# A change to a kernel

A Trainium2 kernel in raw Bass. Each change is traced through the code before it is run; then its result is given, and at the end why.

## The inputs

From the reference program:

~~~python
D_MODEL = 1024
BATCH = 1
SEQ = 256
DEPTH = 1
D_MIX = D_MODEL
D_S5 = D_MIX // 2
S5_GROUP = 16
N_S5_GROUPS = D_S5 // S5_GROUP
S5_STATE = 64
D_GDN = D_MIX - D_S5
GDN_HEAD_DIM = 128
N_GDN_HEADS = D_GDN // GDN_HEAD_DIM
CONV_WIDTH = 4
CHUNK = 64
D_IN = D_S5 + 4 * D_GDN + 2 * N_GDN_HEADS
N_EXPERT_GROUPS = 4
EXPERTS_PER_GROUP = 8
N_EXPERTS = N_EXPERT_GROUPS * EXPERTS_PER_GROUP
TOP_K_IN_GROUP = 2
D_EXPERT = D_MODEL // 4
N_MOD = 6
EPS = 1e-6
DEPTH_2 = 4
N_MIXERS = 3
N_A = (DEPTH_2 + 2) // 3
N_B = (DEPTH_2 + 1) // 3
N_C = DEPTH_2 // 3
D_FF = 2816
NEG_INF = -1e30
HEADS_A = 16
HEAD_DIM_A = D_MODEL // HEADS_A
LEFT_CHUNKS = 8
BAND = (LEFT_CHUNKS + 1) * CHUNK
REL_CLIP = 128
GMLP_CHUNK = 128
D_GATE = D_MODEL
GMLP_GROUPS = 8
GMLP_GROUP_DIM = D_GATE // GMLP_GROUPS
HEADS_C = 8
HEAD_DIM_C = D_MODEL // (2 * HEADS_C)
Q_BLOCK = 128
_drawn_inputs = setup_inputs
def setup_inputs(seed=0):
    out = dict(first_inputs(seed))
    for name, value in second_inputs(seed + 1).items():
        if name != "x":
            out[name + "_2"] = value
    return out
def setup_inputs(seed=0):
    import zlib
    import numpy as np
    out = dict(_drawn_inputs(seed))
    spreads = {}
    factors = {'norm1_g': 3.311,
     'lam_re': 64.0,
     's5_b_re': 4.045,
     's5_b_im': 2.887,
     's5_c_re': 3.217,
     's5_c_im': 3.653,
     'b_glu': 41.285,
     'gdn_norm_g': 3.7,
     'b_ln_g_2': 3.595,
     'b_ln_b_2': 3.162,
     'c_lambda_2': 2.888,
     'norm2_g': 5.974}
    for name, (base, spread) in spreads.items():
        noise = np.random.default_rng([zlib.crc32(name.encode()), seed]).standard_normal(out[name].shape)
        drawn = base * np.exp(spread * noise) if base else spread * noise
        out[name] = jnp.asarray(drawn.astype(out[name].dtype))
    for name, factor in factors.items():
        out[name] = (out[name] * factor).astype(out[name].dtype)
    return out
~~~

## The kernel

This version passes the check below. Parts that the changes do not touch are left out, as marked.

~~~python
import math
from contextlib import ExitStack
import numpy as np
import concourse.bass as bass
from concourse import mybir
F32 = mybir.dt.float32
F32R = mybir.dt.float32r
I32 = mybir.dt.int32
ALU = mybir.AluOpType
ACT = mybir.ActivationFunctionType
AX = mybir.AxisListType.X
P = 128
D = 1024
T = 256
KD = D // P
# ... lines 16 to 18 left out
N_GROUPS = 4
PER_GROUP = 8
D_FF = 2816
HID = 256
FF_STEPS = D_FF // HID
# ... lines 24 to 35 left out
COLS = {}
def _cols(spec):
    at = 0
# ... lines 39 to 75 left out
        self.at = [0, 0, 0]
    def add(self, name, *counts):
        self.base[name] = tuple(self.at)
        self.at = [a + n for a, n in zip(self.at, counts)]
# ... lines 80 to 90 left out
PASSES = []
# ... lines 92 to 96 left out
N_PASS = len(PASSES)
N_BLOCKS = 5
SLABS = []
# ... lines 100 to 104 left out
SLAB_OF = {(e, part): i for i, (e, part, _, _) in enumerate(SLABS)}
N_SLABS = len(SLABS)
FF_PASSES = [(0, 0), (1, 0), (0, 1), (1, 1)] + [(i, t) for i in range(2, FF_STEPS - 2) for t in range(2)] \
    + [(i, t) for t in range(2) for i in (FF_STEPS - 2, FF_STEPS - 1)]
FF_N = len(FF_PASSES)
LAST0, LAST1 = FF_N - 3, FF_N - 1
# ... lines 111 to 116 stand in the diff
FF_SPLIT[2], FF_SPLIT[3] = [6], [7]
for _i in range(2, FF_STEPS - 2):
    FF_SPLIT[2 * _i] = [3 * _i + 2, 3 * _i + 3]
    FF_SPLIT[2 * _i + 1] = [3 * _i + 4]
FF_SPLIT[LAST0 - 2].append(3 * FF_STEPS - 3)
FF_SPLIT[LAST0 - 1] = [3 * FF_STEPS - 2, 3 * FF_STEPS - 4]
FF_SPLIT[LAST0] = [3 * FF_STEPS - 1]
# ... lines 124 to 126 left out
for _l in range(LAYERS):
    _body = [j for n in range(FF_N) for j in FF_SPLIT[n]]
# ... lines 129 to 165 left out
def build(nc, a, out):
    ctx = ExitStack()
    sems = {}
    def S(name):
        if name not in sems:
            sems[name] = ctx.enter_context(nc.semaphore(name))
        return sems[name]
    def sb(name, shape, dt=F32):
        return ctx.enter_context(nc.sbuf_tensor(name, shape, dt))
    with ctx:
        raw, raw_r = [], []
        for s in range(3):
            raw_at = (nc.sbuf_base + 31) // 32 * 32
            raw.append(sb(f"raw{s}", [P, 2048]))
            raw_r.append(nc.alloc_sbuf_tensor_at(f"raw{s}_r", [P, 2048], F32R, offset=raw_at))
        raw0_r, raw1_r, raw2_r = raw_r
        whi = [sb(f"whi{s}", [P, 2048], F32R) for s in range(3)]
        wlo = [sb(f"wlo{s}", [P, 2048], F32R) for s in range(2)]
        wlo2_at = (nc.sbuf_base + 31) // 32 * 32
        wlo.append(sb("wlo2", [P, 2048], F32R))
# ... lines 186 to 194 stand in the diff
        gain_row = sb("gain_row", [P, D])[:]
        scratch = sb("scratch", [P, 4096])
        junk = scratch[:, 0:1024]
        rows = scratch[:, 1024:3072].rearrange("p (s n) -> p s n", s=2)
        sil = scratch[:, 3072:3584]
        h_raw = scratch[:, 3584:4096]
        mats = sb("mats", [P, len(MATS), P])
        cols = sb("cols", [P, NCOLS])
        modc = sb("modc", [P, 4, KD])
        first = sb("first", [P, PER_GROUP + N_GROUPS + N_GROUPS * N_GROUPS])
        small = sb("small", [P, 640])
        half = sb("half", [P, 8])
# ... lines 207 to 221 left out
        psum = ctx.enter_context(nc.psum_tensor("psum", [P, 8, 512], F32))
        acc = psum[:, 0:4, :]
# ... lines 224 to 226 left out
        def col(name, k=0, n=1):
            at = COLS[name][0] + k
# ... lines 229 to 231 left out
        ident = mat("ident")
# ... lines 233 to 244 left out
        def split_hi(act, s, n):
# ... lines 246 to 248 left out
            act.activation(whi[s][:], raw[s][:], ACT.Copy).then_inc(hi_ready[s], 1)
        def split_lo(dve, s, n):
            dve.wait_ge(hi_ready[s], n + 1)
            dve.tensor_tensor(wlo[s][:], raw[s][:], whi[s][:].bitcast(F32), ALU.subtract).then_inc(lo_ready[s], 1)
        places = [(whi[s][:], raw_r[s][:], raw[s][:]) for s in range(3)] + [
            (wlo[0][:], wlo[2][:], wlo2_f[:]),
# ... lines 255 to 261 stand in the diff
        def slab_free(eng, s):
            name, j = STREAM[s]
            if name == "moe":
                e, part = SLABS[j][:2]
                last = max(n for n, p in enumerate(PASSES) if p[0] == e) + 1
            elif name in FFS:
                part = j % 3
                last = pass_no(FFS.index(name), FF_PASSES.index((j // 3, 1))) + 1
# ... lines 270 to 273 left out
            eng.wait_ge(S(("half_used", "pass_gu", "pass_down")[part]), last)
        split_count = [0, 0]
        def slab_hi(act, name, j):
            s = AT[name, j]
            assert s == split_count[0]
            split_count[0] += 1
            hi, _, loaded = place_of(s)
            act.wait_ge(slab_loaded[PLACE[s]], 32 * (USE[s] + 1))
            act.activation(hi, loaded, ACT.Copy).then_inc(S("slab_hi"), 1)
        def slab_lo(dve, name, j):
            s = AT[name, j]
            assert s == split_count[1]
            split_count[1] += 1
            hi, lo, loaded = place_of(s)
            dve.wait_ge(S("slab_hi"), s + 1)
            dve.tensor_tensor(lo, loaded, hi.bitcast(F32), ALU.subtract).then_inc(S("slab_lo"), 1)
        def head_of(name):
            return FF_HEAD if name in FFS else (0, 1, 2, 3)
        def slab_ready(pe, name, j):
            pe.wait_ge(S("slab_lo"), AT[name, j] + 1)
        def slab_views(s, k):
            return (whi[s][:].rearrange("p (k n) -> p k n", k=k), wlo[s][:].rearrange("p (k n) -> p k n", k=k))
        def three(pe, out_ap, lhs, rhs, first, last):
            pe.matmul(out_ap, lhs[0], rhs[0], start=first, stop=False)
            pe.matmul(out_ap, lhs[0], rhs[1], start=False, stop=False)
            return pe.matmul(out_ap, lhs[1], rhs[0], start=False, stop=last)
        def proj_t(pe, views, bank, act0=None, act_k=KD, m0=0):
            hi, lo = views
            for m in range(2):
                for k in range(act_k):
                    if act0 is not None and m == 0 and k % 2 == 0:
                        pe.wait_ge(S("act_lo"), act0 + 2 + k // 2 + 1)
# ... lines 306 to 317 left out
        def proj_n(pe, views, out_of, first_done=None, act0=None, part_of=quarter_of, tiles=(0, 1)):
            hi, lo = views
            for t in tiles:
                for k in range(KD):
                    if act0 is not None and part_of(t, k):
                        pe.wait_ge(S("act_lo"), act0 + part_of(t, k))
# ... lines 324 to 403 left out
        def turn_hi_act(act, n, t):
            for h in range(2):
                act.wait_ge(S("transposed"), 2 * N_PIECES + 4 * (n - 2) + 2 * t + h + 1)
                act.activation(turn_part(act_hi, t, h), th_view(psum[:, 2 * t + h, :]), ACT.Copy).then_inc(S("act_hi"), 1)
        def turn_lo_dve(dve, n, t):
            for h in range(2):
                dve.wait_ge(S("act_hi"), act_before(turn_act_index(n)) + 2 * t + h + 1)
                dve.tensor_tensor(turn_part(act_lo, t, h), th_view(psum[:, 2 * t + h, :]), turn_part(act_hi, t, h).bitcast(F32), ALU.subtract)\
                   .then_inc(S("act_lo"), 1)
# ... lines 413 to 432 left out
        def pre_dve(dve):
            for q, piece in enumerate(PIECES):
                dve.wait_ge(S("act_hi"), q + 1)
                dve.tensor_tensor(act_piece(act_lo, piece), act_piece(act_f, piece), act_piece(act_hi, piece).bitcast(F32), ALU.subtract)\
                   .then_inc(S("act_lo"), 1)
        def pre_mod_act(act, n, n_act, n_f, scales, shifts):
# ... lines 439 to 448 left out
            for q, piece in enumerate(PIECES):
# ... lines 450 to 453 left out
                act.activation(act_piece(act_hi, piece), act_piece(act_f, piece), ACT.Copy).then_inc(S("act_hi"), 1)
# ... lines 455 to 462 left out
        def split_dve(dve, n_act):
            for q in range(4):
                dve.wait_ge(S("act_hi"), act_before(n_act) + q + 1)
                dve.tensor_tensor(act_lo[:, 2 * q:2 * q + 2, :], act_f[:, 2 * q:2 * q + 2, :],
                                  act_hi[:, 2 * q:2 * q + 2, :].bitcast(F32), ALU.subtract).then_inc(S("act_lo"), 1)
        def split_act(act, n_act, n_f):
            for q in range(4):
                act.wait_ge(S("act_f"), 8 * n_f + 2 * q + 2)
                act.activation(act_hi[:, 2 * q:2 * q + 2, :], act_f[:, 2 * q:2 * q + 2, :], ACT.Copy)\
                   .then_inc(S("act_hi"), 1)
# ... lines 473 to 489 left out
        def y_wait(eng, n, t, h):
            l, part = divmod(n, 3)
            if part == 1 and t:
                eng.wait_ge(S("mix_used"), mix_uses(l, n_mix(l) + 2 * h + 1))
            elif part == 1:
                eng.wait_ge(S("y_ready"), 2 + 2 * n + h + 1)
            elif h:
                eng.wait_ge(S("pass_down"), pass_no(2 * l + part // 2, LAST1 if t else LAST0) + 1)
            else:
                eng.wait_ge(S("y_ready"), 2 + 2 * n + t + 1)
# ... lines 500 to 517 left out
        def post_gain(dve, n, t, h):
# ... lines 519 to 524 left out
            dve.tensor_tensor(xn(t)[:, hs], acc[:, 2 * t + h, :], rows[:, row % 2, hs], ALU.mult).then_inc(S("y_gained"), 1)
        def post_x(dve, n, t):
            dve.wait_ge(S("y_gained"), 2 * NT * n + 2 * t + 2)
            dve.wait_ge(S("post_rstd"), NT * n + t + 1)
            for h in range(2):
                hs = slice(h * HALF, (h + 1) * HALF)
# ... lines 531 to 534 left out
                post_pool(pool, n, 1.0 if n % 3 == 1 else 0.5, (t,))
                if n < 3 * LAYERS - 1:
                    pre_pool(pool, n + 3, (t,))
        lg = arena[:, 0:72].rearrange("p (t n) -> p t n", t=NT)
        sel4 = arena[:, 256:320].rearrange("p (t e g) -> p t e g", t=NT, e=PER_GROUP)
# ... lines 540 to 582 stand in the diff
        def ff_next(f):
            return f"mix{f // 2}" if f % 2 == 0 else FFS[f + 1] if f + 1 < len(FFS) else None
        def ff_pe(pe, f):
            for n in range(FF_N):
                ff_up(pe, f, n, 0)
                if n == 0 and f and f % 2 == 0:
                    ff_down(pe, f - 1, LAST1)
                elif n == LAST0 + 1:
                    ff_down(pe, f, LAST0)
                elif n not in (0, 2):
                    ff_turn(pe, f, n - 1)
                ff_up(pe, f, n, 1)
                if n == LAST1 and ff_next(f):
                    turn_pe(pe, ff_norm(f) + 1, 0)
                if n not in (0, 2, LAST0 + 1):
                    ff_down(pe, f, n - 1)
                if n in (1, LAST0, LAST1):
                    ff_turn(pe, f, n)
# ... lines 601 to 616 stand in the diff
            for j in FF_HEAD[2 + f % 2:]:
                slab_hi(act, name, j)
# ... lines 619 to 663 stand in the diff
            n_in, n_out = ff_norm(f), ff_norm(f) + 1
            if f % 2 == 0:
                for j in FF_HEAD[2:]:
                    slab_lo(dve, name, j)
                if f:
                    post_gain(dve, n_in - 3, 1, 0)
                    post_gain(dve, n_in - 3, 1, 1)
                    post_x(dve, n_in - 3, 1)
# ... lines 672 to 710 stand in the diff
            for j in which or range(2):
                if name:
                    split_hi(act, *slab_at(name, j))
        def head_dve(dve, name, *which):
# ... lines 715 to 729 left out
        def cols_pe(pe, name, n0, n1, evac0, act0):
            def one(i, s, act0=None):
                pe.wait_ge(lo_ready[s], i + (PLAN.base[name][s] + 1))
                pe.wait_ge(S("proj_evac"), i * 2 + (evac0 + s - 1))
                proj_t(pe, slab_views(s, KD), 4 + s, act0=act0).then_inc(slab_used[s], 1)
# ... lines 735 to 765 left out
        def wo_pe(pe, l):
            for t in range(NT):
                for j in range(4):
# ... lines 769 to 774 left out
                    elif j % 2:
                        last.then_inc(S("y_ready"), 1)
# ... lines 777 to 813 left out
        at = [64]
# ... lines 815 to 836 left out
        def ada_load(sp, j):
# ... lines 838 to 844 left out
            sp.dma_start(ada_tiles[b].rearrange("p (k n) -> p k n", k=KD), col_slab(a["w_ada"], 256 * j)).then_inc(S(f"ada_loaded{b}"), 16)
# ... lines 846 to 858 left out
        def ada_dve(dve, done, j):
            dve.wait_ge(S("ada_used"), j + 1)
            sem = S("proj_evac" if j < ADA_FIRST else "ada_evac")
            part, c = divmod(j, D // 256)
# ... lines 863 to 866 left out
            else:
                if part < 2:
                    dve.tensor_tensor(diag[:], ada_bank(j).rearrange("p (k n) -> p k n", k=2), rep(ident, 2), ALU.mult).then_inc(sem, 1)
                else:
                    r = slice(32 * c, 32 * c + 32)
                    picked = diag[r].rearrange("p t n -> p (t n)").rearrange("p (k i) -> p k i", k=KD)
                    dve.tensor_tensor(picked, ada_bank(j)[r].rearrange("p (i k) -> p k i", k=KD),
                                      ident[r, r].unsqueeze(1).to_broadcast([32, KD, 32]), ALU.mult).then_inc(sem, 1)
# ... lines 875 to 893 left out
        def s5_param_act(act):
            act.wait_ge(S("cols_loaded"), 16)
            act.activation(c_act, col("c", 0, KD), ACT.Silu).then_inc(S("s5_act"), 1)
            act.activation(step_s, col("log_step", 0, 16), ACT.Exp).then_inc(S("s5_act"), 1)
            act.wait_ge(S("s5_dve"), S5_DVE["s5_lr"][0])
            act.activation(rad_s, lr_s, ACT.Exp).then_inc(S("s5_act"), 1)
# ... lines 900 to 902 left out
        def s5_param_dve(dve, done):
# ... lines 904 to 921 left out
            for lv in range(1, 8):
# ... lines 923 to 926 left out
                dve.tensor_tensor(b_re, pw_a, pw_b, ALU.subtract).then_inc(S("s5_dve"), 1)
# ... lines 928 to 945 left out
        def table_part(eng, done, lv, im, at0, sem):
# ... lines 947 to 952 left out
            eng.tensor_tensor((e_im if im else e_re)[:, :, dst], m1, m2, ALU.add if im else ALU.subtract).then_inc(sem, 1)
# ... lines 954 to 972 left out
        def s5_c_dve(dve, done):
# ... lines 974 to 979 left out
            dve.scalar_tensor_tensor(cx_nim, cx_nim, -1.0, m1, ALU.mult, ALU.subtract).then_inc(S("s5_dve"), 1)
        def s5_carry_pool(pool, done):
            for gg in range(CS5):
                js = slice(gg, S5_TILES, 4)
# ... lines 984 to 989 left out
                pool.tensor_tensor(carry_im[:, js], carry_im[:, js], pw_b[:, js], ALU.add).then_inc(S("s5_pool"), 1)
# ... lines 991 to 1089 left out
        def s5_dve(dve, done):
            dve.wait_ge(S("s5_pool"), S5_POOL["table"][6])
            for g, (c, gg) in enumerate(S5_GROUPS):
# ... lines 1093 to 1097 left out
                js = slice(gg, S5_TILES, 4)
# ... lines 1099 to 1189 left out
        def gdn_pe(pe):
# ... lines 1191 to 1210 left out
            for bank, rhs in ((2, kb), (4, qn)):
                for e in range(TH):
                    ts = slice((e % 2) * P, (e % 2 + 1) * P)
# ... lines 1214 to 1284 left out
        def gdn_act(act):
            for i in range(3):
                act.wait_ge(S("convolved"), 2 * i + 2)
                act.activation(qkv[i], qkv[i], ACT.Silu).then_inc(S("qkv"), 1)
# ... lines 1289 to 1292 left out
            act.activation(e_s, e_s, ACT.Exp, scale=-1.0).then_inc(S("gdn_act"), 1)
            act.activation(bg_s, bg_s, ACT.Exp, scale=-1.0).then_inc(S("gdn_act"), 1)
            act.activation(ea_s, col("a_log", 0, TH), ACT.Exp).then_inc(S("gdn_act"), 1)
# ... lines 1296 to 1300 left out
            act.activation(eg, banks(4), ACT.Exp).then_inc(S("gdn_act"), 1)
            act.wait_ge(S("gc"), 1)
            act.activation(egc_s, gc_s, ACT.Exp).then_inc(S("gdn_act"), 1)
            act.wait_ge(S("tail"), 1)
            act.activation(tail_s, tail_s, ACT.Exp).then_inc(S("gdn_act"), 1)
            act.wait_ge(S("diff"), 1)
            act.activation(diff, diff, ACT.Exp).then_inc(S("gdn_act"), 1)
            head_act(act, "w_out")
            act.wait_ge(S("gdn_pe"), GDN_PE["kc"][0])
            act.activation(nkc, psum[:, 0, :], ACT.Copy, scale=-1.0).then_inc(S("gdn_act"), 1)
            act.wait_ge(S("gdn_pe"), GDN_PE["v_new"][0])
            act.activation(vn0, psum[:, 1, :], ACT.Copy).then_inc(S("gdn_act"), 1)
            act.wait_ge(S("gdn_pe"), GDN_PE["state"][0])
            act.activation(s1, psum[:, 6, :], ACT.Copy).then_inc(S("gdn_act"), 1)
            act.wait_ge(S("gdn_pe"), GDN_PE["v_new"][1])
            act.activation(vn1, psum[:, 7, :], ACT.Copy).then_inc(S("gdn_act"), 1)
            act.wait_ge(S("gdn_pe"), GDN_PE["gdn_o"][0])
            act.activation(o_sq, banks(2), ACT.Square).then_inc(S("gdn_act"), 1)
            act.activation(o_f, banks(2), ACT.Copy).then_inc(S("gdn_act"), 1)
            act.wait_ge(S("head_sums"), 2)
            act.activation(o_r, psum[:, 4, 0:TH], ACT.Sqrt, bias=eps_col, scale=1.0 / DK).then_inc(S("head_root"), 1)
        def gdn_dve(dve, done):
# ... lines 1323 to 1357 left out
            dve.tensor_tensor(tail_s, last_g, gc_s.rearrange("p (h t) -> p h t", h=HEADS)[:, :, 0], ALU.subtract).then_inc(S("tail"), 1)
# ... lines 1359 to 1380 left out
            for lv in range(LEVELS):
# ... lines 1382 to 1385 left out
                for hf in range(2):
                    if lv:
# ... lines 1388 to 1390 left out
                        dve.tensor_tensor(mt, mt, half_blocks(psum[:, 4 + hf, :], lv, 1), ALU.subtract).then_inc(S("inv_done"), 1)
# ... lines 1392 to 1412 left out
        gexp = tiny(NT * N_GROUPS)
        geq = tiny(NT * N_GROUPS)
        gmax, gden, wmax, m1, m2, pair_e, w1, w2 = (tiny(NT) for _ in range(8))
# ... lines 1416 to 1423 left out
        flat = [ap[:].rearrange("p k t -> p (k t)") for ap in (act_f, act_hi, act_lo)]
        def block_r(b, lo):
            base = block4_r[:] if b == 4 else blocks_r[:, 2048 * b:2048 * (b + 1)]
            return base[:, 1024 * lo:1024 * (lo + 1)]
        def block_part(b, lo, half):
            return block_r(b, lo)[:, half * 512:(half + 1) * 512]
        def mod_part(q, half):
            return flat[0][:, (q % 2) * 1024 + half * 512:(q % 2) * 1024 + (half + 1) * 512]
        def mask(t, b):
            return diag[:, t, :] if b == 4 else junk[:, t * 512 + b * P:t * 512 + (b + 1) * P]
# ... lines 1434 to 1440 stand in the diff
            return psum[:, 6 * t:6 * t + 2, :]
        moe_h, moe_sil = (lambda n: pair_of(h_raw, n)), (lambda n: pair_of(sil, n))
        def first_places(eng, r):
            for w in ((0,), (1,), (2,), (0, 2), (1,), (0, 1))[r]:
                eng.wait_ge(slab_used[w], PLAN.base["end"][w])
        def router_pe(pe):
            for t in range(NT):
                for k in range(KD):
                    for q, (pt, k0, nk, _) in enumerate(PIECES):
                        if (pt, k0) == (t, k):
                            pe.wait_ge(S("act_f"), 8 * 2 + sum(p[2] for p in PIECES[:q + 1]) // 2)
# ... lines 1452 to 1482 left out
        def gate_up_pe(pe, n, half):
            e, _, _, b, first_of, last_of = PASSES[n]
            s = SLAB_OF[e, half]
            hi, lo = (ap.rearrange("p (g k n) -> p k g n", g=2, k=4) for ap in place_of(s)[:2])
            if n == first_pass(b):
                pe.wait_ge(S("moe_block_lo"), 2 * Q_OF[b] + half + 1)
            if half == 0 and n >= 2:
                pe.wait_ge(S("pass_turned_lo"), n - 1)
            if first_of:
                pe.wait_ge(S("slab_lo"), s + 1)
# ... lines 1493 to 1497 left out
            last.then_inc(S("pass_gu" if half else "half_used"), 1)
        def turn_h_pe(pe, n):
            pe.wait_ge(S("pass_h"), n + 1)
            for j in range(2):
                last = pe.transpose(gate_up(n)[:, j * P:(j + 1) * P], moe_h(n)[:, j * P:(j + 1) * P], ident)
            last.then_inc(S("pass_turned"), 1)
        def down_pe(pe, n):
            e, _, _, b, first_of, _ = PASSES[n]
            s = SLAB_OF[e, 2]
            pe.wait_ge(S("pass_turned_lo"), n + 1)
            if first_of:
                pe.wait_ge(S("slab_lo"), s + 1)
# ... lines 1510 to 1514 left out
            hi, lo = (ap.rearrange("p (j n) -> p j n", j=2) for ap in place_of(s)[:2])
            hh, hl = (pair_of(ap, n) for ap in turned_h)
            for m in range(2):
                for j in range(2):
                    js, ms = slice(j * P, (j + 1) * P), slice(m * 512, (m + 1) * 512)
                    last = three(pe, moe_acc(b)[:, m, :], (hh[:, js], hl[:, js]), (hi[:, j, ms], lo[:, j, ms]),
                                 n == first_pass(b) and j == 0, n == last_pass(b) and j == 1)
            last.then_inc(S("pass_down"), 1)
# ... lines 1523 to 1528 left out
        def moe_pe(pe):
# ... lines 1530 to 1549 left out
            pe.wait_ge(S("pass_turned_lo"), N_PASS - 1)
# ... lines 1551 to 1560 left out
        def block_hi_act(act, q):
            b = BLOCK_ORDER[q]
            for half in range(2):
                act.wait_ge(S("moe_block_f"), 2 * q + half + 1)
                act.activation(block_part(b, 0, half), mod_part(q, half), ACT.Copy).then_inc(S("moe_block_hi"), 1)
        def y_hi_act(act, b):
            act.wait_ge(S("pass_down"), last_pass(b) + 1)
# ... lines 1568 to 1576 stand in the diff
            slab_hi(act, "moe", 1)
            for n, (e, _, _, b, first_of, _) in enumerate(PASSES):
                fresh = n + 1 < N_PASS and PASSES[n + 1][4]
                for done_b in range(3):
                    if last_pass(done_b) + 2 == n:
                        y_hi_act(act, done_b)
                if fresh:
                    slab_hi(act, "moe", SLAB_OF[PASSES[n + 1][0], 0])
                if n:
                    turned_hi_act(act, n - 1)
                if fresh:
                    slab_hi(act, "moe", SLAB_OF[PASSES[n + 1][0], 1])
                if n < 4:
                    block_hi_act(act, n + 1)
                if n == 4:
                    act.wait_ge(S("moe_turned_raw"), 1)
                    act.activation(turned_r[:, 0:4 * T], banks(2, 2), ACT.Copy)
                    act.activation(turned_r[:, 4 * T:], psum[:, 4, 0:T], ACT.Copy).then_inc(S("moe_turned_masks"), 1)
# ... lines 1595 to 1615 left out
        def moe_h_dve(dve, n):
            _, _, j, b, _, _ = PASSES[n]
            dve.wait_ge(S("pass_sil"), n + 1)
            if n >= 2:
                dve.wait_ge(S("pass_turned"), n - 1)
            w = slot_w[:, b * PER_GROUP + j:b * PER_GROUP + j + 1]
            dve.scalar_tensor_tensor(moe_h(n), moe_sil(n), w, gate_up(n)[:, 256:512], ALU.mult, ALU.mult).then_inc(S("pass_h"), 1)
        def y_lo_dve(dve, b):
            dve.wait_ge(S("moe_y_hi"), b + 1)
            dve.tensor_tensor(block_r(b, 1).rearrange("p (m n) -> p m n", m=2), moe_acc(b),
                              block_r(b, 0).rearrange("p (m n) -> p m n", m=2).bitcast(F32), ALU.subtract).then_inc(S("moe_y_lo"), 1)
        def router_dve(dve, done):
# ... lines 1628 to 1638 left out
            best(gexp, N_GROUPS, gmax, geq, first[:, 4:8]).then_inc(S("moe_groups"), 1)
            dve.tensor_tensor(by(gexp, 4), by(gexp, 4), bc(gmax, 4), ALU.subtract).then_inc(S("group_diff"), 1)
# ... lines 1641 to 1659 left out
            turns = bass.AP(tensor=ranks[:].tensor, offset=ranks[:].offset + 1, ap=[ranks[:].ap[0], [2 * N_GROUPS, NT], [1, N_GROUPS], [1, N_GROUPS]])
            done(dve.tensor_tensor(keys_g.rearrange("p (t d g) -> p t d g", t=NT, d=N_GROUPS), turns,
                                   star.unsqueeze(1).unsqueeze(1).to_broadcast([P, NT, N_GROUPS, N_GROUPS]), ALU.mult))
            done(dve.reduce_sum(keys, keys_g.rearrange("p (e g) -> p e g", g=N_GROUPS), AX))
# ... lines 1664 to 1667 left out
                    last = dve.tensor_scalar(mask(t, b), slot_no[:, at0:at0 + P], keys[:, 4 * t + d:4 * t + d + 1], None, ALU.is_equal)
                last.then_inc(S("moe_mask"), 1)
            done(best(sel, PER_GROUP, m1, oh1, first[:, 0:8]))
            done(dve.scalar_tensor_tensor(sel, oh1, -3.0e38, sel, ALU.mult, ALU.add))
# ... lines 1672 to 1682 stand in the diff
            done(dve.tensor_tensor(w2, w1, pair_e, ALU.mult))
            done(dve.tensor_tensor(by(oh1, 8), by(oh1, 8), bc(w1, 8), ALU.mult))
            done(dve.tensor_tensor(by(oh2, 8), by(oh2, 8), bc(w2, 8), ALU.mult))
            dve.tensor_tensor(oh1, oh1, oh2, ALU.add).then_inc(S("moe_weights"), 1)
            block_lo_dve(dve, 0)
            slab_lo(dve, "moe", 0)
            slab_lo(dve, "moe", 1)
# ... lines 1690 to 1715 left out
        def residual_dve(dve, done):
            gate = mod[:, 2 * D:3 * D].rearrange("p (b n) -> p b n", b=2)
            for t in range(NT):
                if t:
                    dve.wait_ge(slab_used[1], PLAN.base["w_out"][1] + 2)
                else:
                    dve.wait_ge(S("y_ready"), 2)
                done(dve.tensor_tensor(xn(t).rearrange("p (b n) -> p b n", b=2), acc[:, 2 * t:2 * t + 2, :], gate, ALU.mult))
                dve.tensor_tensor(x[:, t, :], x[:, t, :], xn(t), ALU.add).then_inc(S("x_ready"), 1)
        def moe_residual_dve(dve, done):
            gate = mod[:, 5 * D:6 * D].rearrange("p (b n) -> p b n", b=2)
# ... lines 1727 to 1788 left out
        def qkv_act(act, l, j0, j1):
            name = f"mix{l}"
            for j in range(j0, j1):
                if KINDS[l] == 2 and j == 6:
                    act.wait_ge(S("lam_sum"), 1)
                    act.activation(lam_e, psum[:, 7, 0:2], ACT.Exp).then_inc(S("lam_exp"), 1)
                act.wait_ge(S("mix_used"), mix_uses(l, j))
                bank = psum[:, 4 + (j if j < 4 else j % 2), :].rearrange("p (m t) -> p m t", m=2)
                if j < 4:
                    act.activation(v_a[:, :, j * 256:(j + 1) * 256], bank, ACT.Copy).then_inc(S("proj_evac"), 1)
                elif j < 8:
                    act.activation(q_a[:, 2 * j - 8:2 * j - 6, :], bank, ACT.Copy, scale=0.125).then_inc(S("proj_evac"), 1)
                else:
                    act.activation(k_a[:, 2 * j - 16:2 * j - 14, :], bank, ACT.Copy).then_inc(S("proj_evac"), 1)
# ... lines 1803 to 1907 left out
        def att_act(act, l):
# ... lines 1909 to 1919 left out
            def read_out(g):
                act.wait_ge(S("att_o"), TURNS * n + g + 1)
                o = psum[:, 6 + g % 2, 0:T]
                if KINDS[l] == 0:
                    act.activation(act_f[:, g, :], o, ACT.Copy).then_inc(S("act_f"), 1)
# ... lines 1925 to 1931 left out
            for g in range(TURNS):
# ... lines 1933 to 1936 left out
                act.activation(pt_a, banks(4, 2)[:, 0:2 * SC], ACT.Copy).then_inc(S("pt"), 1)
# ... lines 1938 to 2076 left out
        def _(sp):
# ... lines 2078 to 2092 left out
            def ff_halves(f, j):
                i, part = divmod(j, 3)
# ... lines 2095 to 2105 left out
            def expert_halves(j):
                _, part, pos, in_group = SLABS[j]
# ... lines 2108 to 2165 left out
        def _(act):
# ... lines 2167 to 2169 left out
            for part in (2, 5):
                gate = slice(part * D, (part + 1) * D)
# ... lines 2172 to 2319 left out
    for name, part in parts.items():
# ... lines 2321 to 2345 left out
~~~

## The check

Each version is built for the chip and then run in the instruction-level simulator with its race detector on. The run must end, and the outputs must be finite and agree with the reference within bounds. A version can fail by a data race, a semaphore race, a deadlock, NaN or inf, wrong values, a read of memory that it has not written, or a refusal by the build. The simulator fills memory that was never written with NaN and refuses most reads of bytes that still belong to an earlier tile.

## Change 1, to the kernel above

~~~diff
--- before.py
+++ after.py
@@ -111,6 +111,13 @@
 FFS = [f"ff{l}{h}" for l in range(LAYERS) for h in "ab"]
 def pass_no(f, n):
     return N_PASS + FF_N * f + n
+def by_hidden(n):
+    return 2 <= FF_PASSES[n][0] < FF_STEPS - 2
+N_TILED = sum(not by_hidden(n) for n in range(FF_N))
+def turned_before(f, n):
+    return N_PASS + N_TILED * f + sum(not by_hidden(q) for q in range(n))
+def sums_before(f, n):
+    return (FF_N - N_TILED) * f + sum(by_hidden(q) for q in range(n))
 FF_HEAD = (0, 1, 3, 4)
 FF_SPLIT = {n: [] for n in range(FF_N)}
 FF_SPLIT[1] = [2, 5]
@@ -186,9 +193,10 @@
         wlo2_f = nc.alloc_sbuf_tensor_at("wlo2_f", [P, 2048], F32, offset=wlo2_at)
         x = sb("x", [P, NT, D])
         act_f = sb("act_f", [P, KD, T])
-        act_hi = sb("act_hi", [P, KD, T], F32R)
-        act_lo_at = (nc.sbuf_base + 31) // 32 * 32
-        act_lo = sb("act_lo", [P, KD, T], F32R)
+        act_at = (nc.sbuf_base + 31) // 32 * 32
+        act_both = sb("act_both", [P, 2, KD, T], F32R)
+        act_hi, act_lo = act_both[:, 0, :, :], act_both[:, 1, :, :]
+        act_lo_at = act_at + 4 * KD * T
         act_lo_f = nc.alloc_sbuf_tensor_at("act_lo_f", [P, KD * T], F32, offset=act_lo_at)
         h_hi = sb("h_hi", [P, 2, T], F32R)
         h_lo = sb("h_lo", [P, 2, T], F32R)
@@ -255,7 +263,7 @@
             (wlo[1][:], place4_lo[:], arena[:, 12288:14336]), (place5_hi[:], place5_lo[:], arena[:, 10240:12288]),
             (place6_hi[:], place6_lo[:], arena[:, 6144:8192]), (place7_hi[:], place7_lo[:], arena[:, 2048:4096])]
         moe_places = places[:4] + [(wlo[1][:], raw3_r[:], raw3),
-                                   (act_hi[:].rearrange("p k t -> p (k t)"), act_lo[:].rearrange("p k t -> p (k t)"), act_lo_f[:])]
+                                   (act_hi.rearrange("p k t -> p (k t)"), act_lo.rearrange("p k t -> p (k t)"), act_lo_f[:])]
         slab_loaded = [S(f"slab_loaded{r}") for r in range(8)]
         def place_of(s):
             return (moe_places if STREAM[s][0] == "moe" else places)[PLACE[s]]
@@ -540,43 +548,65 @@
         turned_h = [ap[:].rearrange("p m t -> p (m t)") for ap in (h_hi, h_lo)]
         def pair_of(ap, n):
             return ap[:, (n % 2) * 256:(n % 2 + 1) * 256]
+        def sil_and_h(n):
+            return scratch[:, 3072:4096].rearrange("p (w n) -> p w n", w=2)[:, :, (n % 2) * 256:(n % 2 + 1) * 256]
+        def ff_banks_free(pe, f, n):
+            g = pass_no(f, n)
+            if by_hidden(n) and by_hidden(n - 2):
+                pe.wait_ge(S("pass_sum"), sums_before(f, n - 2) + 1)
+            elif by_hidden(n):
+                pe.wait_ge(S("pass_turned_lo"), pass_no(f, 1 if n % 2 == 0 else 3) + 1)
+            elif n >= 4:
+                pe.wait_ge(S("pass_sum"), sums_before(f, FF_N - 6 + (n - FF_N + 4) // 2) + 1)
+            else:
+                pe.wait_ge(S("pass_turned_lo"), g - 3)
         def ff_up(pe, f, n, half):
             i, t = FF_PASSES[n]
-            g = pass_no(f, n)
             if i == 0:
                 pe.wait_ge(S("act_lo"), act_before(turn_act_index(ff_norm(f))) + 2 * t + half + 1)
             if half == 0:
-                pe.wait_ge(S("pass_turned_lo"), g - 3)
+                ff_banks_free(pe, f, n)
             if t == 0:
                 slab_ready(pe, FFS[f], 3 * i + half)
             hi, lo = (ap.rearrange("p (g k n) -> p k g n", g=2, k=4) for ap in place_of(AT[FFS[f], 3 * i + half])[:2])
             for c in range(4):
                 k = 4 * half + c
-                ts = slice(t * P, (t + 1) * P)
-                last = three(pe, gate_up(g).rearrange("p (g n) -> p g n", g=2), (act_hi[:, k, ts], act_lo[:, k, ts]),
-                             (hi[:, c, :, :], lo[:, c, :, :]), k == 0, k == KD - 1)
+                if by_hidden(n):
+                    cs = slice(t * P, (t + 1) * P)
+                    for g in range(2):
+                        both = hidden_banks(n)[:, g, :, :]
+                        pe.matmul(both, hi[:, c, g, cs], act_both[:, :, k, :], start=k == 0, stop=False)
+                        last = pe.matmul(both[:, 0, :], lo[:, c, g, cs], act_hi[:, k, :], start=False, stop=k == KD - 1)
+                else:
+                    ts = slice(t * P, (t + 1) * P)
+                    last = three(pe, tiled_bank(n).rearrange("p (g n) -> p g n", g=2), (act_hi[:, k, ts], act_lo[:, k, ts]),
+                                 (hi[:, c, :, :], lo[:, c, :, :]), k == 0, k == KD - 1)
             last.then_inc(S("pass_gu" if half else "half_used"), 1)
         def ff_turn(pe, f, n):
+            if by_hidden(n):
+                return
             g = pass_no(f, n)
             pe.wait_ge(S("pass_h"), g + 1)
             for j in range(2):
-                last = pe.transpose(gate_up(g)[:, j * P:(j + 1) * P], pair_of(h_raw, g)[:, j * P:(j + 1) * P], ident)
+                last = pe.transpose(tiled_bank(n)[:, j * P:(j + 1) * P], pair_of(h_raw, g)[:, j * P:(j + 1) * P], ident)
             last.then_inc(S("pass_turned"), 1)
         def ff_down(pe, f, n):
-            i, t = FF_PASSES[n]
+            i, part = FF_PASSES[n]
             g = pass_no(f, n)
             pe.wait_ge(S("pass_turned_lo"), g + 1)
-            if t == 0:
+            if part == 0:
                 slab_ready(pe, FFS[f], 3 * i + 2)
             hi, lo = (ap.rearrange("p (j n) -> p j n", j=2) for ap in place_of(AT[FFS[f], 3 * i + 2])[:2])
             hh, hl = (pair_of(ap, g) for ap in turned_h)
-            for m in range(2):
-                for j in range(2):
-                    js, ms = slice(j * P, (j + 1) * P), slice(m * 512, (m + 1) * 512)
-                    last = three(pe, acc[:, 2 * t + m, :], (hh[:, js], hl[:, js]), (hi[:, j, ms], lo[:, j, ms]),
-                                 i == 0 and j == 0, i == FF_STEPS - 1 and j == 1)
-                if m == 0 and i == FF_STEPS - 1:
-                    last.then_inc(S("y_ready"), 1)
+            for t in range(2) if by_hidden(n) else (part,):
+                for m in range(2):
+                    for j in (part,) if by_hidden(n) else range(2):
+                        at, ms = t if by_hidden(n) else j, slice(m * 512, (m + 1) * 512)
+                        js = slice(at * P, (at + 1) * P)
+                        last = three(pe, acc[:, 2 * t + m, :], (hh[:, js], hl[:, js]), (hi[:, j, ms], lo[:, j, ms]),
+                                     i == 0 and j == 0, i == FF_STEPS - 1 and j == 1)
+                    if m == 0 and i == FF_STEPS - 1:
+                        last.then_inc(S("y_ready"), 1)
             last.then_inc(S("pass_down"), 1)
         def ff_norm(f):
             return 2 + 3 * (f // 2) + 2 * (f % 2)
@@ -601,16 +631,34 @@
                 if n == 1:
                     turn_pe(pe, ff_norm(f), 1)
                     ff_down(pe, f, 1)
-        def silu_act(act, g):
-            act.wait_ge(S("pass_gu"), g + 1)
-            if g >= 2:
+        def silu_act(act, n):
+            act.wait_ge(S("pass_gu"), n + 1)
+            if n >= 2:
+                act.wait_ge(S("pass_h"), n - 1)
+            act.activation(pair_of(sil, n), gate_up(n)[:, 0:256], ACT.Silu).then_inc(S("pass_sil"), 1)
+        def turned_hi_act(act, n):
+            act.wait_ge(S("pass_turned"), n + 1)
+            if n >= 2:
+                act.wait_ge(S("pass_down"), n - 1)
+            act.activation(pair_of(turned_h[0], n), gate_up(n)[:, 0:256], ACT.Copy).then_inc(S("pass_turned_hi"), 1)
+        def ff_silu_act(act, f, n):
+            g = pass_no(f, n)
+            if by_hidden(n):
+                act.wait_ge(S("pass_sum"), sums_before(f, n) + 1)
+            else:
+                act.wait_ge(S("pass_gu"), g + 1)
                 act.wait_ge(S("pass_h"), g - 1)
-            act.activation(pair_of(sil, g), gate_up(g)[:, 0:256], ACT.Silu).then_inc(S("pass_sil"), 1)
-        def turned_hi_act(act, g):
-            act.wait_ge(S("pass_turned"), g + 1)
-            if g >= 2:
-                act.wait_ge(S("pass_down"), g - 1)
-            act.activation(pair_of(turned_h[0], g), gate_up(g)[:, 0:256], ACT.Copy).then_inc(S("pass_turned_hi"), 1)
+            gate = pair_of(sil, g) if by_hidden(n) else tiled_bank(n)[:, 0:256]
+            act.activation(pair_of(sil, g), gate, ACT.Silu).then_inc(S("pass_sil"), 1)
+        def ff_hi_act(act, f, n):
+            g = pass_no(f, n)
+            if by_hidden(n):
+                act.wait_ge(S("pass_h"), g + 1)
+            else:
+                act.wait_ge(S("pass_turned"), turned_before(f, n) + 1)
+            act.wait_ge(S("pass_down"), g - 1)
+            h = pair_of(h_raw, g) if by_hidden(n) else tiled_bank(n)[:, 0:256]
+            act.activation(pair_of(turned_h[0], g), h, ACT.Copy).then_inc(S("pass_turned_hi"), 1)
         def ff_act(act, f):
             name, nxt = FFS[f], ff_next(f)
             n_in, n_out = ff_norm(f), ff_norm(f) + 1
@@ -619,45 +667,68 @@
             if f and f % 2 == 0:
                 post_act(act, n_in - 3, 1)
             slab_hi(act, name, FF_SPLIT[1][0])
-            silu_act(act, pass_no(f, 0))
+            ff_silu_act(act, f, 0)
             if f:
                 turn_sums_act(act, n_in, 1)
             slab_hi(act, name, FF_SPLIT[1][1])
-            turned_hi_act(act, pass_no(f, 0))
-            silu_act(act, pass_no(f, 1))
-            turned_hi_act(act, pass_no(f, 1))
+            ff_hi_act(act, f, 0)
+            ff_silu_act(act, f, 1)
+            ff_hi_act(act, f, 1)
             turn_hi_act(act, n_in, 1)
             for n in range(2, LAST0):
-                if n > 2:
-                    turned_hi_act(act, pass_no(f, n - 1))
-                for j in FF_SPLIT[n]:
-                    slab_hi(act, name, j)
-                silu_act(act, pass_no(f, n))
-            turned_hi_act(act, pass_no(f, LAST0 - 1))
-            silu_act(act, pass_no(f, LAST0))
+                if n in (3, 4):
+                    ff_hi_act(act, f, n - 1)
+                if by_hidden(n):
+                    ff_silu_act(act, f, n)
+                    slab_hi(act, name, FF_SPLIT[n][0])
+                    ff_hi_act(act, f, n)
+                    for j in FF_SPLIT[n][1:]:
+                        slab_hi(act, name, j)
+                else:
+                    for j in FF_SPLIT[n]:
+                        slab_hi(act, name, j)
+                    ff_silu_act(act, f, n)
+            ff_hi_act(act, f, LAST0 - 1)
+            ff_silu_act(act, f, LAST0)
             slab_hi(act, name, FF_SPLIT[LAST0][0])
             if nxt:
                 slab_hi(act, nxt, head_of(nxt)[0])
-            turned_hi_act(act, pass_no(f, LAST0))
+            ff_hi_act(act, f, LAST0)
             post_act(act, n_out - 3, 0)
             if nxt:
                 slab_hi(act, nxt, head_of(nxt)[1])
-            silu_act(act, pass_no(f, LAST0 + 1))
+            ff_silu_act(act, f, LAST0 + 1)
             if nxt:
                 turn_sums_act(act, n_out, 0)
-            turned_hi_act(act, pass_no(f, LAST0 + 1))
-            silu_act(act, pass_no(f, LAST1))
+            ff_hi_act(act, f, LAST0 + 1)
+            ff_silu_act(act, f, LAST1)
             if nxt:
                 turn_hi_act(act, n_out, 0)
-            turned_hi_act(act, pass_no(f, LAST1))
-        def h_dve(dve, g):
+            ff_hi_act(act, f, LAST1)
+        def turned_lo_dve(dve, n):
+            dve.wait_ge(S("pass_turned_hi"), n + 1)
+            dve.tensor_tensor(pair_of(turned_h[1], n), gate_up(n)[:, 0:256], pair_of(turned_h[0], n).bitcast(F32), ALU.subtract)\
+               .then_inc(S("pass_turned_lo"), 1)
+        def ff_sum_dve(dve, f, n):
+            g = pass_no(f, n)
+            if not by_hidden(n - 2):
+                dve.wait_ge(S("pass_turned"), turned_before(f, n - 2) + 1)
+            dve.wait_ge(S("pass_gu"), g + 1)
+            dve.reduce_sum(sil_and_h(g), hidden_banks(n).rearrange("p g s t -> p g t s"), AX).then_inc(S("pass_sum"), 1)
+        def ff_h_dve(dve, f, n):
+            g = pass_no(f, n)
             dve.wait_ge(S("pass_sil"), g + 1)
-            if g >= 2:
-                dve.wait_ge(S("pass_turned"), g - 1)
-            dve.tensor_tensor(pair_of(h_raw, g), pair_of(sil, g), gate_up(g)[:, 256:512], ALU.mult).then_inc(S("pass_h"), 1)
-        def turned_lo_dve(dve, g):
+            if n < 4:
+                dve.wait_ge(S("pass_turned"), turned_before(f, n) - 1)
+            elif n >= FF_N - 2:
+                dve.wait_ge(S("pass_turned"), turned_before(f, n - 2) + 1)
+            up = pair_of(h_raw, g) if by_hidden(n) else tiled_bank(n)[:, 256:512]
+            dve.tensor_tensor(pair_of(h_raw, g), pair_of(sil, g), up, ALU.mult).then_inc(S("pass_h"), 1)
+        def ff_lo_dve(dve, f, n):
+            g = pass_no(f, n)
             dve.wait_ge(S("pass_turned_hi"), g + 1)
-            dve.tensor_tensor(pair_of(turned_h[1], g), gate_up(g)[:, 0:256], pair_of(turned_h[0], g).bitcast(F32), ALU.subtract)\
+            h = pair_of(h_raw, g) if by_hidden(n) else tiled_bank(n)[:, 0:256]
+            dve.tensor_tensor(pair_of(turned_h[1], g), h, pair_of(turned_h[0], g).bitcast(F32), ALU.subtract)\
                .then_inc(S("pass_turned_lo"), 1)
         def ff_dve(dve, f):
             name, nxt = FFS[f], ff_next(f)
@@ -672,39 +743,47 @@
             else:
                 post_x(dve, n_in - 3, 1)
                 slab_lo(dve, name, FF_HEAD[3])
-            h_dve(dve, pass_no(f, 0))
+            ff_h_dve(dve, f, 0)
             slab_lo(dve, name, FF_SPLIT[1][0])
             if f:
                 pre_rows_dve(dve, n_in, (1,))
-            turned_lo_dve(dve, pass_no(f, 0))
+            ff_lo_dve(dve, f, 0)
             slab_lo(dve, name, FF_SPLIT[1][1])
-            h_dve(dve, pass_no(f, 1))
-            turned_lo_dve(dve, pass_no(f, 1))
+            ff_h_dve(dve, f, 1)
+            ff_lo_dve(dve, f, 1)
             turn_lo_dve(dve, n_in, 1)
             for n in range(2, LAST0):
-                if n > 2:
-                    turned_lo_dve(dve, pass_no(f, n - 1))
-                for j in FF_SPLIT[n]:
-                    slab_lo(dve, name, j)
-                h_dve(dve, pass_no(f, n))
-            turned_lo_dve(dve, pass_no(f, LAST0 - 1))
-            h_dve(dve, pass_no(f, LAST0))
+                if n in (3, 4):
+                    ff_lo_dve(dve, f, n - 1)
+                if by_hidden(n):
+                    ff_sum_dve(dve, f, n)
+                    ff_h_dve(dve, f, n)
+                    slab_lo(dve, name, FF_SPLIT[n][0])
+                    ff_lo_dve(dve, f, n)
+                    for j in FF_SPLIT[n][1:]:
+                        slab_lo(dve, name, j)
+                else:
+                    for j in FF_SPLIT[n]:
+                        slab_lo(dve, name, j)
+                    ff_h_dve(dve, f, n)
+            ff_lo_dve(dve, f, LAST0 - 1)
+            ff_h_dve(dve, f, LAST0)
             slab_lo(dve, name, FF_SPLIT[LAST0][0])
-            turned_lo_dve(dve, pass_no(f, LAST0))
+            ff_lo_dve(dve, f, LAST0)
             if nxt:
                 slab_lo(dve, nxt, head_of(nxt)[0])
             post_gain(dve, n_out - 3, 0, 0)
             post_gain(dve, n_out - 3, 0, 1)
             post_x(dve, n_out - 3, 0)
-            h_dve(dve, pass_no(f, LAST0 + 1))
+            ff_h_dve(dve, f, LAST0 + 1)
             if nxt:
                 slab_lo(dve, nxt, head_of(nxt)[1])
                 pre_rows_dve(dve, n_out, (0,))
-            turned_lo_dve(dve, pass_no(f, LAST0 + 1))
-            h_dve(dve, pass_no(f, LAST1))
+            ff_lo_dve(dve, f, LAST0 + 1)
+            ff_h_dve(dve, f, LAST1)
             if nxt:
                 turn_lo_dve(dve, n_out, 0)
-            turned_lo_dve(dve, pass_no(f, LAST1))
+            ff_lo_dve(dve, f, LAST1)
         def slab_at(name, j):
             return PLAN.slab_at(name, j)
         def head_act(act, name, *which):
@@ -1434,7 +1513,11 @@
         def gathered(q, half):
             return psum[:, 2 + 2 * (q % 2) + half, :]
         def gate_up(n):
-            return psum[:, 6 + n % 2, :] if n < N_PASS else psum[:, 4 + n % 4, :]
+            return psum[:, 6 + n % 2, :]
+        def tiled_bank(n):
+            return psum[:, 4 + (n if n < 4 else n - (FF_N - 4)), :]
+        def hidden_banks(n):
+            return psum[:, 4 + 2 * (n % 2):6 + 2 * (n % 2), :].rearrange("p g (s t) -> p g s t", s=2)
         def moe_acc(b):
             return psum[:, 0:2, :] if b < 3 else psum[:, 2 * b - 4:2 * b - 2, :]
         def moe_y(t):
@@ -1568,9 +1651,9 @@
             act.activation(block_r(b, 0).rearrange("p (m n) -> p m n", m=2), moe_acc(b), ACT.Copy).then_inc(S("moe_y_hi"), 1)
         def moe_act(act):
             act.wait_ge(S("group_diff"), 1)
-            act.activation(gexp, gexp, ACT.Exp).then_inc(S("group_exp"), 1)
+            act.activation(gexp, gexp, ACT.Exp).then_inc(S("moe_exp"), 1)
             act.wait_ge(S("pair_diff"), 1)
-            act.activation(pair_e, pair_e, ACT.Exp).then_inc(S("pair_exp"), 1)
+            act.activation(pair_e, pair_e, ACT.Exp).then_inc(S("moe_exp"), 1)
             act.activation(warm, warm, ACT.Silu)
             block_hi_act(act, 0)
             slab_hi(act, "moe", 0)
@@ -1672,11 +1755,11 @@
             done(best(sel, PER_GROUP, m2, oh2, first[:, 0:8]))
             dve.tensor_tensor(pair_e, m2, m1, ALU.subtract).then_inc(S("pair_diff"), 1)
             block_dve(dve, 0, 0)
-            dve.wait_ge(S("group_exp"), 1)
+            dve.wait_ge(S("moe_exp"), 1)
             done(dve.reduce_sum(gden, by(gexp, 4), AX))
             done(dve.reciprocal(gden, gden))
             block_dve(dve, 0, 1)
-            dve.wait_ge(S("pair_exp"), 1)
+            dve.wait_ge(S("moe_exp"), 2)
             done(dve.tensor_scalar(w1, pair_e, 1.0, None, ALU.add))
             done(dve.reciprocal(w1, w1))
             done(dve.tensor_tensor(w1, w1, gden, ALU.mult))
~~~

### Trace

1. Hunks in order.
- Helpers `by_hidden`, `N_TILED`, `turned_before`, `sums_before`: counts for `pass_turned` and the new `pass_sum`.
- `act_hi` and `act_lo` become halves of `act_both`; `act_lo_at` moves; `moe_places` follows.
- `sil_and_h`, `ff_banks_free`, `ff_up`, `ff_turn`, `ff_down`: middle passes run by hidden half in PSUM banks 4 to 7.
- ScalarE: `ff_silu_act`, `ff_hi_act`, new order in `ff_act`.
- VectorE: `ff_sum_dve`, `ff_h_dve`, `ff_lo_dve`, new order in `ff_dve`.
- `gate_up` keeps banks 6 and 7; `tiled_bank` and `hidden_banks` are new.
- `group_exp` and `pair_exp` merge into `moe_exp`.

2. Numbers. FF_STEPS = 11, FF_N = 4 + 14 + 4 = 22, LAST0 = 19, LAST1 = 21. Passes 4 to 17 are (2,0) to (8,1), all hidden. Passes 18 to 21 are (9,0), (10,0), (9,1), (10,1). N_TILED = 8, and each f has 14 sums. `tiled_bank` gives 4, 5, 6, 7 for passes 0 to 3 and again for 18 to 21. `hidden_banks` gives 4 and 5 for even n, 6 and 7 for odd n.

3. Layout. `act_lo_at = act_at + 4 * KD * T` is 8192 bytes on, the start of `act_both[:, 1]`. The total size is unchanged. `flat` slices the views with `ap[:]`, and (k t) stays contiguous in each half.

4. Matmuls. `both` is [P, 2, 256], 512 fp32, one bank. The moving operand `act_both[:, :, k, :]` has 512 columns in (s t) order. `start=k == 0` fires once per bank, since g selects the bank. The second matmul adds lo·hi into columns 0 to 255, whose bits the first one set, as the Trainium skill page "PSUM — Partial Sum Buffer" describes. Summing over s gives the three products of `three`. The reduce reads [P, g, t, s] from PSUM as its single input and writes gate into `sil` and up into `h_raw` at slot g % 2: scratch 3072 + w·512 matches both views. Both token tiles of `act_both` are written by then, because passes 0 to 3 waited on `act_lo` for t = 0 and t = 1.

5. Down projection. A hidden pass holds h as [hidden half, 256 tokens]. `js` picks tokens t and `j = part` picks the weight rows, so the contraction is right. `start` occurs only at i = 0, in passes 0 and 2; `y_ready` only at i = 10. `slab_free` still waits for pass (i,1), the last reader of each slab.

6. Are the banks free when PE writes them?
- Pass 4 (banks 4, 5) waits `pass_turned_lo` ≥ pass_no(f,1)+1, which covers the last reads of passes 0 and 1.
- Pass 5 (banks 6, 7): `by_hidden(3)` is false, so it waits pass_no(f,3)+1.
- Passes 6 to 17 wait for the sum of n−2.
- Passes 18 and 19: 16 + 0 // 2 and 16 + 1 // 2 both give 16, the last reader of banks 4 and 5. Passes 20 and 21 give 17, for banks 6 and 7.
- Passes 0 to 3 wait g−3, meaning passes 18 to 21 of f−1, the same banks in order.
No bank is written early.

7. Does the wait of pass 5 block? PE at n = 4 runs up(4,0), `ff_turn(3)`, up(4,1), down(3). ScalarE at n = 4 starts with `ff_hi_act(3)`, needing `pass_turned` ≥ turned_before(f,3)+1 and `pass_down` ≥ g−1, which is down(1), issued at n = 1. VectorE then runs `ff_lo_dve(3)`. The wait is met.

8. Slabs against passes. FF_SPLIT[4] = [8, 9], [5] = [10], [6] = [11, 12]. up(4) needs slabs 6 and 7, split at n = 2 and 3. down(4) at n = 5 needs 8, split during n = 4. up(6) needs 9 and 10, split after lo(4) and h(5); neither depends on up(6). hi(n) needs down(n−2), which PE issues at iteration n−1. At the end [16] = [26, 27], [17] = [28, 30], [18] = [31, 29], [19] = [32]. up(18) needs 27 and 28; 28 follows silu(17), which needs only up(17). up(19) needs 30 and 31, split before silu(18). down(18) needs 29. The split order within each list is kept, so the asserts hold. The load places depend on lines 129 to 165 and 270 to 273, which are left out.

9. `pass_turned` counts: turned_before(f,n) for n = 0..3 is base+0..3, and for 18..21 base+4..7, where base = N_PASS + 8f. `ff_h_dve` for n < 4 waits base+n−1, the turn two tiled passes back, the last reader of the same `h_raw` slot. For n = 20, 21 it waits for the turns of 18, 19. `ff_sum_dve` for n = 4, 5 waits for the turns of 2, 3. Every target is reached.

10. The sum overwrites slots `sil` and `h_raw` of pass n−2. Who read them?
- ScalarE silu(n−2) and hi(n−2): VectorE waited on `pass_sil` and `pass_turned_hi` for both.
- VectorE h(n−2) read `sil`: hi(n−2) waited on `pass_h`, and lo(n−2) waited on hi.
- VectorE lo(n−2) read `h_raw`. `ff_sum_dve(n)` waits `pass_gu` ≥ g+1. PE issues down(n−2), which waits `pass_turned_lo` for n−2, at iteration n−1, before up(n). The chain closes, though no direct wait is written.

11. h(n) in place on `h_raw` follows sum(n) on VectorE. It waits `pass_sil`, and that silu waited `pass_sum`, so the same-engine read after write is covered. lo(n) reads h(n) through hi(n), which waited `pass_h`.

12. Passes 18 and 19 have no turn wait in `ff_h_dve`. h(18) overwrites the `h_raw` slot read by lo(16) and hi(16). It waits silu(18), which waits up(18); PE issued down(16) at n = 17, after lo(16). h(19) against lo(17): up(19) follows down(17) at n = 18. silu(18) rewrites `sil` after `pass_h` ≥ g−1, which is h(16). Both are ordered.

13. `turned_h` slots. hi(n) waits `pass_down` ≥ g−1, the down(n−2) that read the slot, and that down waited lo(n−2). lo(n) inherits this through `pass_turned_hi`. In hidden passes only VectorE reads the banks, so no two readers meet in one bank.

14. `moe_exp` now takes two increments from consecutive ScalarE activations. Can the wait for 1 be met by the second? The Trainium skill page "PSUM — Partial Sum Buffer" states the ScalarE queue is strict FIFO; it does not state completion order. The second Exp stands behind `act.wait_ge(S("pair_diff"), 1)`, and `pair_diff` is raised before VectorE waits on `moe_exp`, so no cycle forms. Both increments come from one engine in one stream, the first issued before the wait that releases the second. No second engine raises the semaphore.

15. Weighing. No wait target is unreachable, no bank is reused early and the arithmetic matches. The riskiest new access is `ff_sum_dve` overwriting the `h_raw` slot that lo(n−2) read; it is closed by `dve.wait_ge(S("pass_gu"), g + 1)` together with `pe.wait_ge(S("pass_turned_lo"), g + 1)` in `ff_down`. Lesser risks are the two-bank strided reduce at build time, the merged `moe_exp`, and the unprinted slab placement. The version is expected to pass.

Verdict before the run: it passes the check (chance of passing: 77 in 100).

### Result

The version passed the check.

## Why change 1 passed

A near version read memory that it had not written, or went out of bounds:

~~~text
RuntimeError: Attempt to read data for sbuf tensor act_both (id: 21) accessed memory that's potentially conflicting with
  - act_hi_53 (line 198, 
~~~

From that version to this one (the hunks that bear on the fault; 4 others are left out):

~~~diff
--- before.py
+++ after.py
@@ -196,7 +196,6 @@
         act_at = (nc.sbuf_base + 31) // 32 * 32
         act_both = sb("act_both", [P, 2, KD, T], F32R)
-        act_hi = nc.alloc_sbuf_tensor_at("act_hi", [P, KD, T], F32R, offset=act_at)
+        act_hi, act_lo = act_both[:, 0, :, :], act_both[:, 1, :, :]
         act_lo_at = act_at + 4 * KD * T
-        act_lo = nc.alloc_sbuf_tensor_at("act_lo", [P, KD, T], F32R, offset=act_lo_at)
         act_lo_f = nc.alloc_sbuf_tensor_at("act_lo_f", [P, KD * T], F32, offset=act_lo_at)
         h_hi = sb("h_hi", [P, 2, T], F32R)
~~~

The weakest place is the new moving operand in `ff_up`: `pe.matmul(both, hi[:, c, g, cs], act_both[:, :, k, :], ...)`, first met at pass 4. It reads 512 columns under the name `act_both`, while ScalarE and VectorE write those bytes through `act_hi` and `act_lo`.

The line `act_hi, act_lo = act_both[:, 0, :, :], act_both[:, 1, :, :]` keeps it right: both names are views, so each write is a write to `act_both`.

The near version made `act_hi` and `act_lo` separate tensors with `alloc_sbuf_tensor_at`, at `act_at` and 8192 bytes further on. Its message refuses a read of `act_both` that conflicts with `act_hi_53`. The instruction is not named; it is likely this matmul, the only printed read through the bare name.

The rule is read from the message, which is cut off, and from the check's refusal of most reads of bytes that still belong to an earlier tile: in the simulator most reads under one tensor's name of bytes last written under another's are refused. The addresses are the same in both layouts, and an effect on the chip is not run.

One alias remains here: `act_lo_f` overlays the low half as a load place for expert slabs. `slab_lo` and `turn_lo_dve` rewrite those bytes through `act_lo`, and passes 0 and 2 wait on `S("act_lo")` before pass 4 reads.

The trace in hindsight. Steps 10 to 13 closed the slot orderings, and step 6 closed the banks from pass 4 on. Step 10 lists the readers of a hidden pass n−2; at n = 4 and 5 the reader of `h_raw` is the turn, which step 9 covers. Step 6, passes 0 to 3 wait for "passes 18 to 21 of f−1": at f = 0 that count names MoE passes, and at odd f a mixer that uses banks 4 to 7 runs in between, so step 6 names no wait that frees the banks there. Steps 3 and 4 checked layout and timing of `act_both` but never asked under which name its bytes are written, the risk the near version shows; step 15 ranked another access first.

Step 4, "passes 0 to 3 waited on `act_lo`": the wait stands under `i == 0`, so passes 0 and 2 only.

Step 8, silu(17) "needs only up(17)": it waits `pass_sum`, and that sum stands behind lo(16) on VectorE.

Step 8 rested on left-out slab placement. The result settles, for build and simulator, the two-bank reduce, `moe_exp` and that placement.

To carry over. When a change reads two SBUF buffers through one new combined tensor, check that their writers use views of that tensor rather than separate allocations at the same offset, and that any remaining alias is rewritten under the reading name first.
